# A change to a kernel

A Trainium2 kernel in Tile for eight cores. Each change is traced through the code before it is run; then its result is given, and at the end why.

## The reference

~~~python
import jax, jax.numpy as jnp
from jax import lax
import numpy as np
D_MODEL = 1024
BATCH = 1
SEQ = 1024
DEPTH = 1
HEAD_DIM = 128
HEADS_PER_GROUP = 4
DILATION_GROUPS = ((128, 1), (512, 4), (2048, 16))
N_GROUPS = 3
ATT_WIDTH = HEADS_PER_GROUP * HEAD_DIM
QKV_WIDTH = N_GROUPS * ATT_WIDTH
BAND_BLOCK = 128
LRU_WIDTH = D_MODEL
LRU_BLOCKS = 16
LRU_BLOCK_DIM = LRU_WIDTH // LRU_BLOCKS
CONV_WIDTH = 4
LRU_C = 8.0
N_BRANCHES = 2
NORM_EPS = 1e-6
NEG_INF = -1e30
SPLIT_SIZES = (QKV_WIDTH, QKV_WIDTH, QKV_WIDTH, ATT_WIDTH, LRU_WIDTH, LRU_WIDTH, N_BRANCHES * D_MODEL)
IN_WIDTH = 3 * QKV_WIDTH + ATT_WIDTH + 2 * LRU_WIDTH + N_BRANCHES * D_MODEL
kernel_name = "hybrid_dilated_attn_rglru_block"
def rms_norm(x, gain):
    xf = x.astype(jnp.float32)
    y = xf * lax.rsqrt(jnp.mean(xf * xf, axis=-1, keepdims=True) + NORM_EPS)
    return (y * gain.astype(jnp.float32)).astype(x.dtype)
def dilated_window_group(q, k, v, window, dilation):
    B, S, H, Dh = q.shape
    span = window // dilation
    L = S // dilation
    n_blk = -(-L // BAND_BLOCK)
    Lp = n_blk * BAND_BLOCK
    def to_sub(t):
        t = t.astype(jnp.float32).reshape(B, L, dilation, H, Dh).transpose(0, 2, 1, 3, 4)
        return jnp.pad(t, ((0, 0), (0, 0), (0, Lp - L), (0, 0), (0, 0)))
    def band(t):
        t = jnp.pad(to_sub(t), ((0, 0), (0, 0), (BAND_BLOCK, 0), (0, 0), (0, 0)))
        t = t.reshape(B, dilation, n_blk + 1, BAND_BLOCK, H, Dh)
        return jnp.concatenate([t[:, :, :-1], t[:, :, 1:]], axis=3)
    qs = to_sub(q).reshape(B, dilation, n_blk, BAND_BLOCK, H, Dh)
    kb = band(k)
    vb = band(v)
    s = jnp.einsum('brnqhd,brnkhd->brnhqk', qs, kb) * (Dh ** -0.5)
    qi = jnp.arange(BAND_BLOCK)[:, None] + BAND_BLOCK
    ki = jnp.arange(2 * BAND_BLOCK)[None, :]
    dist = qi - ki
    key_pos = jnp.arange(n_blk)[:, None, None] * BAND_BLOCK + ki[None] - BAND_BLOCK
    valid = (dist >= 0) & (dist <= span) & (key_pos >= 0)
    s = jnp.where(valid[None, None, :, None], s, NEG_INF)
    m = jnp.max(s, axis=-1)
    p = jnp.exp(s - m[..., None])
    l = jnp.sum(p, axis=-1)
    m = jnp.swapaxes(m, -1, -2)
    l = jnp.swapaxes(l, -1, -2)
    o = jnp.einsum('brnhqk,brnkhd->brnqhd', p, vb) / l[..., None]
    def from_sub(t):
        t = t.reshape((B, dilation, Lp) + t.shape[4:])[:, :, :L]
        t = jnp.swapaxes(t, 1, 2)
        return t.reshape((B, S) + t.shape[3:])
    return from_sub(o), from_sub(m), from_sub(l)
def dilated_attention(q, k, v):
    B, S, _ = q.shape
    shp = (B, S, N_GROUPS, HEADS_PER_GROUP, HEAD_DIM)
    qg, kg, vg = q.reshape(shp), k.reshape(shp), v.reshape(shp)
    outs, maxes, dens = [], [], []
    for g, (window, dilation) in enumerate(DILATION_GROUPS):
        o, m, l = dilated_window_group(qg[:, :, g], kg[:, :, g], vg[:, :, g], window, dilation)
        outs.append(o)
        maxes.append(m)
        dens.append(l)
    o = jnp.stack(outs, 0)
    m = jnp.stack(maxes, 0)
    l = jnp.stack(dens, 0)
    wgt = l * jnp.exp(m - jnp.max(m, axis=0, keepdims=True))
    o = jnp.sum(wgt[..., None] * o, axis=0) / jnp.sum(wgt, axis=0)[..., None]
    return o.reshape(B, S, ATT_WIDTH).astype(q.dtype)
def causal_depthwise_conv(u, w, b):
    S = u.shape[1]
    up = jnp.pad(u, ((0, 0), (CONV_WIDTH - 1, 0), (0, 0)))
    y = b
    for j in range(CONV_WIDTH):
        y = y + up[:, CONV_WIDTH - 1 - j: CONV_WIDTH - 1 - j + S] * w[j]
    return y
def rg_lru(u, w_rg, b_rg, w_ig, b_ig, lru_lambda):
    B, S, _ = u.shape
    uf = u.astype(jnp.float32)
    ub = uf.reshape(B, S, LRU_BLOCKS, LRU_BLOCK_DIM)
    r = jax.nn.sigmoid(jnp.einsum('bshi,hij->bshj', ub, w_rg.astype(jnp.float32)).reshape(B, S, LRU_WIDTH) + b_rg.astype(jnp.float32))
    i = jax.nn.sigmoid(jnp.einsum('bshi,hij->bshj', ub, w_ig.astype(jnp.float32)).reshape(B, S, LRU_WIDTH) + b_ig.astype(jnp.float32))
    log_a = -LRU_C * r * jax.nn.softplus(-lru_lambda.astype(jnp.float32))
    a = jnp.exp(log_a)
    xin = jnp.sqrt(-jnp.expm1(2.0 * log_a)) * (i * uf)
    def combine(left, right):
        a1, b1 = left
        a2, b2 = right
        return a1 * a2, a2 * b1 + b2
    _, h = lax.associative_scan(combine, (a, xin), axis=1)
    return h.astype(u.dtype)
def hybrid_layer(x, c, w_mod, b_mod, g_pre, w_in, conv_w, conv_b, w_rg, b_rg, w_ig, b_ig,
                 lru_lambda, w_pa, w_pb, w_o, g_post):
    mod = jax.nn.silu(c) @ w_mod + b_mod
    shift, scale, gate = jnp.split(mod[:, None, :], 3, axis=-1)
    h = rms_norm(x, g_pre) * (1 + scale) + shift
    proj = h @ w_in
    split_at = [int(v) for v in np.cumsum(SPLIT_SIZES)[:-1]]
    q, k, v, g_att, u, g_lru, merge = jnp.split(proj, split_at, axis=-1)
    y_a = (dilated_attention(q, k, v) * jax.nn.silu(g_att)) @ w_pa
    u = causal_depthwise_conv(u, conv_w, conv_b)
    y_b = (rg_lru(u, w_rg, b_rg, w_ig, b_ig, lru_lambda) * jax.nn.silu(g_lru)) @ w_pb
    gate_a, gate_b = jnp.split(jax.nn.sigmoid(merge), N_BRANCHES, axis=-1)
    out = (gate_a * y_a + gate_b * y_b) @ w_o
    return x + gate * rms_norm(out, g_post)
def setup_float32(seed: int = 0) -> dict:
    key = jax.random.key(0)
    ks = jax.random.split(key, 20)
    f32 = jnp.float32
    nrm = lambda k, shape, s: jax.random.normal(k, shape, f32) * s
    u = jax.random.uniform(ks[13], (DEPTH, LRU_WIDTH), f32, 0.9, 0.999)
    a_base = u ** (1.0 / LRU_C)
    lru_lambda = jnp.log(a_base) - jnp.log1p(-a_base)
    return {
        "x": nrm(ks[0], (BATCH, SEQ, D_MODEL), 1.0),
        "c": nrm(ks[1], (BATCH, D_MODEL), 1.0),
        "w_mod": nrm(ks[2], (DEPTH, D_MODEL, 3 * D_MODEL), 0.5 * D_MODEL ** -0.5),
        "b_mod": nrm(ks[3], (DEPTH, 3 * D_MODEL), 0.01),
        "g_pre": 1.0 + nrm(ks[4], (DEPTH, D_MODEL), 0.05),
        "w_in": nrm(ks[5], (DEPTH, D_MODEL, IN_WIDTH), D_MODEL ** -0.5),
        "conv_w": nrm(ks[6], (DEPTH, CONV_WIDTH, LRU_WIDTH), CONV_WIDTH ** -0.5),
        "conv_b": nrm(ks[7], (DEPTH, LRU_WIDTH), 0.01),
        "w_rg": nrm(ks[8], (DEPTH, LRU_BLOCKS, LRU_BLOCK_DIM, LRU_BLOCK_DIM), LRU_BLOCK_DIM ** -0.5),
        "b_rg": nrm(ks[9], (DEPTH, LRU_WIDTH), 0.01),
        "w_ig": nrm(ks[10], (DEPTH, LRU_BLOCKS, LRU_BLOCK_DIM, LRU_BLOCK_DIM), LRU_BLOCK_DIM ** -0.5),
        "b_ig": nrm(ks[11], (DEPTH, LRU_WIDTH), 0.01),
        "lru_lambda": lru_lambda,
        "w_pa": nrm(ks[14], (DEPTH, ATT_WIDTH, D_MODEL), ATT_WIDTH ** -0.5),
        "w_pb": nrm(ks[15], (DEPTH, LRU_WIDTH, D_MODEL), LRU_WIDTH ** -0.5),
        "w_o": nrm(ks[16], (DEPTH, D_MODEL, D_MODEL), D_MODEL ** -0.5),
        "g_post": 1.0 + nrm(ks[17], (DEPTH, D_MODEL), 0.05),
    }
def reference_float32(x, c, w_mod, b_mod, g_pre, w_in, conv_w, conv_b, w_rg, b_rg, w_ig, b_ig,
              lru_lambda, w_pa, w_pb, w_o, g_post):
    for layer in range(DEPTH):
        x = hybrid_layer(x, c, w_mod[layer], b_mod[layer], g_pre[layer], w_in[layer],
                         conv_w[layer], conv_b[layer], w_rg[layer], b_rg[layer],
                         w_ig[layer], b_ig[layer], lru_lambda[layer], w_pa[layer],
                         w_pb[layer], w_o[layer], g_post[layer])
    return x
_drawn_inputs = setup_float32
def setup_float32(seed=0):
    import zlib
    import numpy as np
    out = dict(_drawn_inputs(seed))
    spreads = {}
    factors = {'b_mod': 4.248,
     'g_pre': 3.398,
     'conv_b': 6.839,
     'b_rg': 64.0,
     'b_ig': 58.432,
     'g_post': 4.083}
    for name, (base, spread) in spreads.items():
        noise = np.random.default_rng([zlib.crc32(name.encode()), seed]).standard_normal(out[name].shape)
        drawn = base * np.exp(spread * noise) if base else spread * noise
        out[name] = __import__('jax').numpy.asarray(drawn.astype(out[name].dtype))
    for name, factor in factors.items():
        out[name] = (out[name] * factor).astype(out[name].dtype)
    return out
def setup_inputs():
    return {k: jnp.asarray(v).astype(jnp.bfloat16) for k, v in setup_float32(0).items()}
def reference(**inputs):
    out = reference_float32(**{k: v.astype(jnp.float32) for k, v in inputs.items()})
    return jax.tree.map(lambda v: v.astype(jnp.bfloat16), out)
~~~

## The kernel

This version passes the check below.

~~~python
import concourse.bass as bass
from concourse.libnrt import PhysicalAddress, get_dma_mask_from_physical, logical_to_physical_core_id
from concourse import mybir
F32 = mybir.dt.float32
BF = mybir.dt.bfloat16
AF = mybir.ActivationFunctionType
ALU = mybir.AluOpType
AX = mybir.AxisListType
MESH = ("core_a", "core_b", "hbm")
GROUPS = [list(range(8))]
NEG = -1.0e30
EPS = 1e-6
SCALE = 128.0 ** -0.5
def input_shard_spec():
    return {
        "w_mod": (None, None, MESH),
        "b_mod": (None, MESH),
        "conv_w": (None, None, MESH),
        "conv_b": (None, MESH),
        "w_rg": (None, MESH, None, None),
        "w_ig": (None, MESH, None, None),
        "b_rg": (None, MESH),
        "b_ig": (None, MESH),
        "lru_lambda": (None, MESH),
    }
def kernel(tc, ins, outs):
    nc = tc.nc
    out = outs[0]
    x = ins["x"][0]
    w_in = ins["w_in"][0]
    w_mod = ins["w_mod"][0]
    from contextlib import ExitStack
    with ExitStack() as es:
        es.enter_context(nc.allow_low_precision(reason="bf16 activations"))
        es.enter_context(nc.allow_non_contiguous_dma(reason="weight column slices"))
        dpool = es.enter_context(tc.tile_pool(name="dpool", bufs=1, space=bass.MemoryType.DRAM))
        cst = es.enter_context(tc.sbuf_pool(name="cst", bufs=1))
        wp = es.enter_context(tc.sbuf_pool(name="wp", bufs=1))
        act = es.enter_context(tc.sbuf_pool(name="act", bufs=1))
        tmp = es.enter_context(tc.sbuf_pool(name="tmp", bufs=2))
        ps = es.enter_context(tc.psum_pool(name="ps", bufs=6))
        pacc = es.enter_context(tc.psum_pool(name="pacc", bufs=1))
        E = mybir.EngineType
        es.enter_context(tc.manual_schedule(engines={E.PE, E.Activation, E.DVE, E.Pool, E.SP}))
        def bank(name="mm"):
            return ps.tile([128, 512], F32, tag="bank", name=name)
        c_sb = cst.tile([128, 8], BF, name="c_sb")
        nc.sync.dma_start(out=c_sb[:], in_=ins["c"][0].rearrange("(p k) -> p k", k=8))
        wmod_sb = wp.tile([128, 8, 384], BF, name="wmod_sb", tag="wmod")
        nc.sync.dma_start(out=wmod_sb[:], in_=w_mod.rearrange("(p k) c -> p k c", k=8))
        bmod_sb = cst.tile([1, 384], BF, name="bmod_sb")
        gp8 = cst.tile([8, 128], BF, name="gp8")
        rank_sp = nc.sync.partition_id()
        head = rank_sp // 2
        par_sp = rank_sp % 2
        xv = x.rearrange("(t i two) d -> two t i d", i=128, two=2)
        x_sb = []
        for t in range(4):
            if t % 2 == 0:
                xp = act.tile([128, 2, 1024], BF, name=f"x_{t}", tag=f"x{t}")
            xt = xp[:, t % 2]
            nc.sync.dma_start(out=xt, in_=xv[bass.ds(par_sp, 1), t, :, :].rearrange("o i d -> (o i) d"))
            x_sb.append(xt)
            if t == 1:
                nc.sync.dma_start(out=bmod_sb[:], in_=ins["b_mod"][:, :])
                nc.sync.dma_start(out=gp8[:], in_=ins["g_pre"][0].rearrange("(k p) -> k p", p=128))
        wv = w_in.rearrange("(k p) c -> p k c", p=128)
        def load_cols(name, idx_expr, hold=False, tag=None):
            t = wp.tile([128, 8, 128], BF, name=name, tag=tag or name)
            if hold:
                nc.gpsimd.memset(t[0:1, 0, 0:1], 0.0)
            nc.sync.dma_start(out=t[:], in_=wv[:, :, bass.ds(idx_expr * 128, 128)])
            return t
        nc.scalar.preload_act_table_set("natural_log_exp_and_others")
        ident = cst.tile([128, 128], BF, name="ident")
        nc.gpsimd.memset(ident[:], 1.0)
        nc.gpsimd.affine_select(
            out=ident[:], in_=ident[:], compare_op=ALU.is_equal, fill=0.0, base=0, pattern=[[-1, 128]], channel_multiplier=1
        )
        identf = cst.tile([128, 128], F32, name="identf")
        nc.gpsimd.tensor_copy(identf[:], ident[:])
        ones_bf = cst.tile([128, 128], BF, name="ones_bf")
        nc.vector.memset(ones_bf[:], 1.0)
        zero = cst.tile([128, 384], BF, name="zero")
        nc.vector.memset(zero[:], 0.0)
        epst = cst.tile([128, 1], F32, name="epst")
        nc.vector.memset(epst[:], EPS)
        u_sb = act.tile([128, 1028], F32, name="u_sb")
        nc.vector.memset(u_sb[:, 0:4], 0.0)
        wgate = cst.tile([128, 2, 128], BF, name="wgate")
        nc.vector.memset(wgate[:], 0.0)
        gp24 = cst.tile([24, 128], BF, name="gp24")
        nc.vector.memset(gp24[:], 0.0)
        modall = cst.tile([24, 128], F32, name="modall")
        hT_oth = act.tile([128, 8, 512], BF, name="hT_oth", tag="hTo")
        kv_oth = act.tile([128, 1024], BF, name="kv_oth")
        gR = act.tile([128, 8, 256], BF, name="gR")
        lruR = act.tile([128, 8, 128], BF, name="lruR")
        attR = act.tile([128, 8, 64], BF, name="attR")
        es2 = es.enter_context(ExitStack())
        cc = es2.enter_context(
            tc.collective(
                replica_groups=GROUPS, sems=8,
                shared_outs=[modall[:], hT_oth[:], kv_oth[:], gR[:], lruR[:], attR[:]],
            )
        )
        se = cst.tile([128, 3, 8], F32, name="se")
        nc.scalar.activation(out=se[:, 0], in_=c_sb[:], func=AF.Exp, scale=-1.0)
        nc.vector.tensor_scalar(out=se[:, 1], in0=se[:, 0], scalar1=1e30, scalar2=1.0, op0=ALU.min, op1=ALU.add)
        nc.vector.reciprocal(out=se[:, 2], in_=se[:, 1])
        sc_bf = cst.tile([128, 8], BF, name="sc_bf")
        nc.vector.tensor_mul(out=sc_bf[:], in0=se[:, 2], in1=c_sb[:])
        warm = bank("warm")
        for i_ in range(12):
            nc.tensor.matmul(warm[:, 0:384], lhsT=ones_bf[:], rhs=zero[:], start=True, stop=True)
        pmod = bank("pmod")
        for k in range(8):
            nc.tensor.matmul(pmod[0:1, 0:384], lhsT=sc_bf[:, k : k + 1], rhs=wmod_sb[:, k], start=(k == 0), stop=(k == 7))
        for i_ in range(5):
            nc.tensor.matmul(warm[:, 0:384], lhsT=ones_bf[:], rhs=zero[:], start=True, stop=True)
        modrow = cst.tile([1, 384], F32, name="modrow")
        nc.vector.tensor_add(out=modrow[:], in0=pmod[0:1, 0:384], in1=bmod_sb[:])
        inc = cc.remote_dma_broadcast_einops(
            modall[:], modrow[:], remote_sem=cc.sems[0], repeat="R o (w f) -> S (R o w) f", sizes={"w": 3}
        )
        cc.wait_inc(cc.sems[0], inc, acquire=[modall[:]])
        w_q, w_k, w_v = {}, {}, {}
        w_k[0] = load_cols("wk0", head + 12, hold=True)
        w_v[0] = load_cols("wv0", head + 24)
        w_q[0] = load_cols("wq0", head)
        w_u = load_cols("wu", rank_sp + 40)
        lrows = cst.tile([8, 128], BF, name="lrows")
        nc.sync.dma_start(out=lrows[0:4, :], in_=ins["conv_w"][0])
        for i_, nm in enumerate(("conv_b", "b_rg", "b_ig", "lru_lambda")):
            nc.sync.dma_start(out=lrows[4 + i_ : 5 + i_, :], in_=ins[nm][:, :])
        ss = tmp.tile([128, 4], F32, name="ss")
        ssb = tmp.tile([128, 4], F32, name="ssb")
        ls = tmp.tile([128, 4], F32, name="ls")
        rs = tmp.tile([128, 4], F32, name="rs")
        def sumsq_act(t, lo, hi):
            junk = tmp.tile([128, 1024], BF, name="junk", tag="junk", bufs=2)
            nc.scalar.activation(out=junk[:, 0 : hi - lo], in_=x_sb[t][:, lo:hi], func=AF.Square, accum_out=ss[:, t : t + 1])
        def sumsq_dve(t, lo, hi):
            junk = tmp.tile([128, 512], BF, name="junkd", bufs=1)
            nc.vector.scalar_tensor_tensor(
                out=junk[:, 0 : hi - lo], in0=x_sb[t][:, lo:hi], scalar=1.0, in1=x_sb[t][:, lo:hi], op0=ALU.mult,
                op1=ALU.mult, accum_out=ssb[:, t : t + 1],
            )
        def rstd(lo, hi):
            nc.scalar.activation(out=ls[:, lo:hi], in_=ss[:, lo:hi], func=AF.Ln, scale=1.0 / 1024, bias=epst[:])
            nc.scalar.activation(out=rs[:, lo:hi], in_=ls[:, lo:hi], func=AF.Exp, scale=-0.5)
        sumsq_act(0, 0, 1024)
        sumsq_dve(1, 0, 512)
        sumsq_act(1, 512, 1024)
        nc.vector.tensor_add(out=ss[:, 1:2], in0=ss[:, 1:2], in1=ssb[:, 1:2])
        rstd(0, 2)
        sumsq_dve(2, 512, 1024)
        sumsq_act(2, 0, 512)
        pcol = bank("pcol")
        nc.tensor.matmul(pcol[:, 0:8], lhsT=gp8[:], rhs=ident[0:8, 0:8], start=True, stop=True)
        pmt = bank("pmt")
        nc.tensor.matmul(pmt[:, 0:24], lhsT=modall[:], rhs=identf[0:24, 0:24], start=True, stop=True)
        pmv = pmt[:, 0:24].rearrange("p (w r) -> p w r", w=3)
        for i_ in range(4):
            nc.tensor.matmul(warm[:, 0:384], lhsT=ones_bf[:], rhs=zero[:], start=True, stop=True)
        gcol = cst.tile([128, 8], F32, name="gcol")
        nc.vector.tensor_copy(gcol[:], pcol[:, 0:8])
        shift = cst.tile([128, 8], F32, name="shift")
        gs = cst.tile([128, 8], F32, name="gs")
        nc.vector.tensor_copy(shift[:], pmv[:, 0])
        nc.vector.scalar_tensor_tensor(out=gs[:], in0=pmv[:, 1], scalar=1.0, in1=gcol[:], op0=ALU.add, op1=ALU.mult)
        hT_own = act.tile([128, 8, 512], BF, name="hT_own", tag="hTw")
        diags = [tmp.tile([128, 128], BF, name="dg", bufs=4) for _ in range(4)]
        def diag(t, eng):
            eng.tensor_scalar(out=diags[t][:], in0=ident[:], scalar1=rs[:, t : t + 1], scalar2=None, op0=ALU.mult)
        def transposes(th):
            for k2 in range(4):
                pt = bank("pt")
                for k in (2 * k2, 2 * k2 + 1):
                    o = 256 * (k % 2)
                    for t in range(2):
                        nc.tensor.matmul(
                            pt[:, o + 128 * t : o + 128 * t + 128], lhsT=x_sb[2 * th + t][:, 128 * k : 128 * k + 128],
                            rhs=diags[2 * th + t][:], start=True, stop=True,
                        )
                if th == 0 and k2 == 2:
                    diag(3, nc.vector)
                for k in (2 * k2, 2 * k2 + 1):
                    o = 256 * (k % 2)
                    dst = hT_own[:, k, 256 * th : 256 * th + 256]
                    if k2 % 2 == 0:
                        nc.vector.tensor_scalar(
                            out=dst, in0=pt[:, o : o + 256], scalar1=gs[:, k : k + 1], scalar2=shift[:, k : k + 1],
                            op0=ALU.mult, op1=ALU.add,
                        )
                    else:
                        nc.scalar.activation(
                            out=dst, in_=pt[:, o : o + 256], func=AF.Identity, scale=gs[:, k : k + 1], bias=shift[:, k : k + 1]
                        )
        diag(0, nc.vector)
        diag(1, nc.vector)
        sumsq_dve(3, 512, 1024)
        sumsq_act(3, 0, 512)
        nc.vector.tensor_add(out=ss[:, 2:4], in0=ss[:, 2:4], in1=ssb[:, 2:4])
        rstd(2, 4)
        diag(2, nc.gpsimd)
        transposes(0)
        transposes(1)
        hTs = (hT_own, hT_oth)
        def proj(w, half, name):
            p = bank(name)
            for k in range(8):
                nc.tensor.matmul(p[:], lhsT=w[:, k], rhs=hTs[half][:, k], start=(k == 0), stop=(k == 7))
            return p
        def vproj(g, name):
            p = bank(name)
            for b in range(4):
                for k in range(8):
                    hk = hT_own[:, k]
                    l = hk[:, 128 * b : 128 * b + 128] if g == 0 else gorder(hk, 1)[:, b // 2, b % 2]
                    nc.tensor.matmul(p[:, 128 * b : 128 * b + 128], lhsT=l, rhs=w_v[g][:, k], start=(k == 0), stop=(k == 7))
            return p
        def gorder(ap, g):
            if g == 1:
                return ap.rearrange("p (b i s) -> p s b i", b=2, s=2)
            if g == 2:
                return ap.rearrange("p (l m e) -> p m e l", m=4, e=2)
            return ap
        def gshape(ap, g):
            if g == 1:
                return ap.rearrange("p (s b i) -> p s b i", b=2, s=2)
            if g == 2:
                return ap.rearrange("p (m e l) -> p m e l", m=4, e=2)
            return ap
        kv_own = act.tile([128, 1024], BF, name="kv_own")
        p = bank("pk0")
        pv = bank("pv0")
        for th in range(2):
            for k in range(8):
                nc.tensor.matmul(
                    p[:, 256 * th : 256 * th + 256], lhsT=w_k[0][:, k], rhs=hT_own[:, k, 256 * th : 256 * th + 256],
                    start=(k == 0), stop=(k == 7),
                )
            for b in range(2 * th, 2 * th + 2):
                for k in range(8):
                    nc.tensor.matmul(
                        pv[:, 128 * b : 128 * b + 128], lhsT=hT_own[:, k, 128 * b : 128 * b + 128], rhs=w_v[0][:, k],
                        start=(k == 0), stop=(k == 7),
                    )
        nc.vector.tensor_copy(kv_own[:, 0:512], p[:])
        nc.scalar.activation(out=kv_own[:, 512:1024], in_=pv[:], func=AF.Copy)
        for arm in tc.SwitchCoreId([mybir.EngineType.Pool], n=128):
            dst = PhysicalAddress.from_phys(logical_to_physical_core_id(arm.logical ^ 1, arm.node_id_4), node_id=arm.node_id_4)
            to = dict(pid=dst.pnc, routing_id=dst.rid, dma_engine_mask=get_dma_mask_from_physical(arm.pa.phys, dst.phys))
            for i_ in range(2):
                cc.remote_dma(hT_oth[:, 4 * i_ : 4 * i_ + 4], hT_own[:, 4 * i_ : 4 * i_ + 4], remote_sem=cc.sems[1], **to)
        cc.wait_inc(cc.sems[1], 32, acquire=[hT_oth[:]])
        w_q[1] = load_cols("wq1", head + 4, hold=True)
        w_k[1] = load_cols("wk1", head + 16)
        w_q[2] = load_cols("wq2", head + 8)
        w_k[2] = load_cols("wk2", head + 20)
        for n_, nm in enumerate(("w_rg", "w_ig")):
            for b_ in range(2):
                nc.sync.dma_start(
                    out=wgate[64 * b_ : 64 * b_ + 64, n_, 64 * b_ : 64 * b_ + 64], in_=ins[nm][0, b_]
                )
        for arm in tc.SwitchCoreId([mybir.EngineType.Pool], n=128):
            dst = PhysicalAddress.from_phys(logical_to_physical_core_id(arm.logical ^ 1, arm.node_id_4), node_id=arm.node_id_4)
            to = dict(pid=dst.pnc, routing_id=dst.rid, dma_engine_mask=get_dma_mask_from_physical(arm.pa.phys, dst.phys))
            cc.remote_dma(kv_oth[:], kv_own[:], remote_sem=cc.sems[2], **to)
        cc.wait_inc(cc.sems[2], 16, acquire=[kv_oth[:]])
        w_v[1] = load_cols("wv1", head + 28, hold=True)
        w_v[2] = load_cols("wv2", head + 32)
        w_g = load_cols("wg", rank_sp + 48)
        w_ga = load_cols("wga", head + 36)
        w_m = wp.tile([128, 8, 256], BF, name="wm")
        nc.sync.dma_start(out=w_m[:], in_=wv[:, :, bass.ds(rank_sp * 256 + 7168, 256)])
        wpb_sb = wp.tile([128, 8, 1024], BF, name="wpb_sb")
        nc.sync.dma_start(out=wpb_sb[:], in_=ins["w_pb"][0].rearrange("(k p) c -> p k c", p=128))
        wpa_sb = wp.tile([128, 4, 1024], BF, name="wpa_sb")
        nc.sync.dma_start(out=wpa_sb[:], in_=ins["w_pa"][0].rearrange("(k p) c -> p k c", p=128))
        nc.sync.dma_start(out=gp24[16:24, :], in_=ins["g_post"][0].rearrange("(k p) -> k p", p=128))
        wo_sb = wp.tile([128, 8, 1024], BF, name="wo_sb")
        nc.sync.dma_start(out=wo_sb[:], in_=ins["w_o"][0].rearrange("(k p) c -> p k c", p=128))
        xo_sb = cst.tile([128, 1024], BF, name="xo_sb")
        nc.sync.dma_start(
            out=xo_sb[:], in_=x.rearrange("(s p) d -> s p d", p=128)[bass.ds(rank_sp, 1), :, :].rearrange("o p d -> (o p) d")
        )
        rank = nc.partition_id()
        par = rank % 2
        oth = 1 - par
        def sel(t, base, step, cm, n=128, src=None):
            nc.gpsimd.affine_select(
                out=t, in_=t if src is None else src, compare_op=ALU.is_ge, fill=NEG, base=base,
                pattern=step if isinstance(step, list) else [[step, n]], channel_multiplier=cm,
            )
        mB = cst.tile([128, 5, 128], BF, name="mB")
        sel(mB[:, 0], 0, 1, -1, src=zero[:, :128])
        sel(mB[:, 0], 64, -1, 1)
        sel(mB[:, 1], -64, -1, 1, src=zero[:, :128])
        sel(mB[:, 2], 0, 1, -1, src=zero[:, :128])
        sel(mB[:, 3], 0, -1, 1, src=zero[:, :128])
        sel(mB[:, 4], 0, 1, -1, src=zero[:, :128])
        sel(mB[:, 4, 64:128], -64, [[0, 64]], 1)
        mBo2 = cst.tile([128, 2, 2, 128], BF, name="mBo2")
        for v in range(2):
            sel(mBo2[:, v, 0], -(1 - v), 1, -1, src=zero[:, :128])
            sel(mBo2[:, v, 0], 64 - v, -1, 1)
            sel(mBo2[:, v, 1], -(64 + v), -1, 1, src=zero[:, :128])
        mBo = cst.tile([128, 2, 128], BF, name="mBo")
        nc.gpsimd.tensor_copy(mBo[:].unsqueeze(1), mBo2[:, bass.ds(par, 1)])
        mA0 = cst.tile([128, 2, 192], BF, name="mA0")
        mAo2 = cst.tile([128, 2, 192], BF, name="mAo2")
        sel(mA0[:, 0], 0, 1, -1, 192, src=zero[:, :192])
        sel(mA0[:, 0], 64, -1, 1, 192)
        for v in range(2):
            sel(mAo2[:, v], -v, 1, -1, 192, src=zero[:, :192])
            sel(mAo2[:, v], 63 + v, -1, 1, 192)
        nc.gpsimd.tensor_copy(mA0[:, 1:2], mAo2[:, bass.ds(par, 1)])
        mA0f = cst.tile([128, 2, 128], BF, name="mA0f")
        nc.gpsimd.tensor_copy(mA0f[:], mA0[:, :, 64:192])
        mA1 = cst.tile([128, 384], BF, name="mA1")
        sel(mA1[:, 0:128], 0, -1, 1, src=zero[:, :128])
        sel(mA1[:, 128:256], 0, 1, -1, src=zero[:, :128])
        sel(mA1[:, 256:384], 0, -1, 1, src=zero[:, :128])
        mA2 = cst.tile([128, 128], BF, name="mA2")
        sel(mA2[:], 0, -1, 1, src=zero[:, :128])
        sel(mA2[:, 0:64], 63, [[0, 64]], -1)
        qT, kT = {}, {}
        qT[0] = act.tile([128, 512], BF, name="qT0")
        p = proj(w_q[0], 0, "pq0")
        nc.scalar.activation(out=qT[0][:], in_=p[:], func=AF.Copy)
        plc = bank("plc")
        nc.tensor.matmul(plc[:, 0:8], lhsT=lrows[:], rhs=ident[0:8, 0:8], start=True, stop=True)
        lcol = cst.tile([128, 8], F32, name="lcol")
        nc.vector.tensor_copy(lcol[:], plc[:, 0:8])
        hb = cst.tile([128, 2], F32, name="hb")
        nc.vector.tensor_scalar(out=hb[:], in0=lcol[:, 5:7], scalar1=0.5, scalar2=None, op0=ALU.mult)
        spt = cst.tile([128, 6], F32, name="spt")
        lam = lcol[:, 7:8]
        nc.vector.tensor_scalar(out=spt[:, 0:1], in0=lam, scalar1=-1.0, scalar2=0.0, op0=ALU.mult, op1=ALU.max)
        nc.scalar.activation(out=spt[:, 1:2], in_=lam, func=AF.Abs)
        nc.scalar.activation(out=spt[:, 2:3], in_=spt[:, 1:2], func=AF.Exp, scale=-1.0)
        nc.scalar.activation(out=spt[:, 3:4], in_=spt[:, 2:3], func=AF.Ln, bias=1.0)
        nc.vector.tensor_add(out=spt[:, 4:5], in0=spt[:, 0:1], in1=spt[:, 3:4])
        zc = cst.tile([128, 4], F32, name="zc")
        for i_, m_ in enumerate((4.0, -4.0, -8.0)):
            nc.vector.tensor_scalar(out=zc[:, i_ : i_ + 1], in0=spt[:, 4:5], scalar1=m_, scalar2=None, op0=ALU.mult)
        nc.scalar.preload_act_table_set("exp_and_others")
        uview = u_sb[:, 4:1028].rearrange("p (j two) -> p two j", two=2)
        for half in range(2):
            p = proj(w_u, half, "pu")
            nc.scalar.activation(
                out=uview[:, bass.ds(par if half == 0 else oth, 1), :], in_=p[:].unsqueeze(1), func=AF.Copy
            )
        uc = act.tile([128, 1024], F32, name="uc")
        nc.vector.tensor_scalar(
            out=uc[:], in0=u_sb[:, 4:1028], scalar1=lcol[:, 0:1], scalar2=lcol[:, 4:5], op0=ALU.mult, op1=ALU.add
        )
        for j in range(1, 4):
            nc.vector.scalar_tensor_tensor(
                out=uc[:], in0=u_sb[:, 4 - j : 1028 - j], scalar=lcol[:, j : j + 1], in1=uc[:], op0=ALU.mult, op1=ALU.add
            )
        uc_bf = act.tile([128, 1024], BF, name="uc_bf")
        nc.gpsimd.tensor_copy(uc_bf[:], uc[:])
        kT[0] = (kv_own[:, 0:512], kv_oth[:, 0:512])
        mt = act.tile([128, 12], F32, name="mt")
        def masked_max(col, scores, mask, w):
            jk = tmp.tile([128, 384], F32, name="jk")
            nc.vector.tensor_tensor_reduce(
                out=jk[:, 0:w], in0=scores, in1=mask, scale=-1.0, scalar=3.0e38, op0=ALU.add, op1=ALU.min,
                accum_out=mt[:, col : col + 1],
            )
        for g in (1, 2):
            qT[g] = act.tile([128, 512], BF, name=f"qT{g}")
            p = proj(w_q[g], 0, f"pq{g}")
            nc.scalar.activation(out=gshape(qT[g][:], g), in_=gorder(p[:], g), func=AF.Copy)
            kT[g] = act.tile([128, 512], BF, name=f"kT{g}")
            p = proj(w_k[g], 0, f"pk{g}")
            nc.scalar.activation(out=gshape(kT[g][:], g), in_=gorder(p[:], g), func=AF.Copy)
            if g == 1:
                for b in range(4):
                    pa = bank("pa0")
                    w = 192 if b else 128
                    for e in range(2):
                        lo = 128 * b + 128 - w
                        nc.tensor.matmul(
                            pa[:, e * w : e * w + w], lhsT=qT[0][:, 128 * b : 128 * b + 128], rhs=kT[0][e][:, lo : lo + w],
                            start=True, stop=True,
                        )
                    if b:
                        masked_max(b, pa[:, 0:384], mA0[:].rearrange("p e c -> p (e c)"), 384)
                    else:
                        masked_max(0, pa[:, 0:256], mA0f[:].rearrange("p e c -> p (e c)"), 256)
        tr = act.tile([128, 1024], F32, name="tr", tag="tr")
        ti = act.tile([128, 1024], F32, name="ti")
        for n_, t_ in enumerate((tr, ti)):
            for hh in range(2):
                p = bank("pri")
                nc.tensor.matmul(p[:], lhsT=wgate[:, n_], rhs=uc_bf[:, 512 * hh : 512 * hh + 512], start=True, stop=True)
                nc.scalar.activation(
                    out=t_[:, 512 * hh : 512 * hh + 512], in_=p[:], func=AF.Tanh, scale=0.5, bias=hb[:, n_ : n_ + 1]
                )
        av = act.tile([128, 1024], F32, name="av", tag="x0")
        a2 = act.tile([128, 1024], F32, name="a2", tag="x2")
        nc.scalar.activation(out=av[:], in_=tr[:], func=AF.Exp, scale=zc[:, 1:2], bias=zc[:, 1:2])
        nc.scalar.activation(out=a2[:], in_=tr[:], func=AF.Exp, scale=zc[:, 2:3], bias=zc[:, 2:3])
        nc.scalar.activation(out=tr[:], in_=tr[:], func=AF.Tanh, scale=zc[:, 0:1], bias=zc[:, 0:1])
        for s in range(2):
            pa = bank("pa1")
            o = 256 * s
            nc.tensor.matmul(pa[:, 0:128], lhsT=qT[1][:, o : o + 128], rhs=kT[1][:, o : o + 128], start=True, stop=True)
            nc.tensor.matmul(pa[:, 128:384], lhsT=qT[1][:, o + 128 : o + 256], rhs=kT[1][:, o : o + 256], start=True, stop=True)
            masked_max(4 + 2 * s, pa[:, 0:128], mA1[:, 0:128], 128)
            masked_max(5 + 2 * s, pa[:, 128:384], mA1[:, 128:384], 256)
        pa = bank("pa2")
        for m in range(4):
            sl = slice(128 * m, 128 * m + 128)
            nc.tensor.matmul(pa[:, sl], lhsT=qT[2][:, sl], rhs=kT[2][:, sl], start=True, stop=True)
        for m in range(4):
            masked_max(8 + m, pa[:, 128 * m : 128 * m + 128], mA2[:], 128)
        mtb = act.tile([128, 12], BF, name="mtb")
        nc.vector.tensor_copy(mtb[:], mt[:])
        nc.vector.scalar_tensor_tensor(out=ti[:], in0=ti[:], scalar=1.0, in1=uc[:], op0=ALU.add, op1=ALU.mult)
        v_1 = act.tile([128, 4, 128], BF, name="v_1")
        p = vproj(1, "pv1")
        nc.scalar.activation(out=v_1[:].rearrange("p b c -> p (b c)"), in_=p[:], func=AF.Copy)
        pm = [bank("pm") for _ in range(3)]
        for g in range(3):
            for b in range(4):
                i_ = 4 * g + b
                if g == 0:
                    o = pm[0][:, 128 * b : 128 * b + 128]
                elif g == 1:
                    o = gorder(pm[1][:], 1)[:, b // 2, b % 2]
                else:
                    o = gorder(pm[2][:], 2)[:, b]
                nc.tensor.matmul(
                    o, lhsT=mtb[:, i_ : i_ + 1].broadcast_to([128, 128]),
                    rhs=ident[:] if g < 2 else ident[:].rearrange("p (e l) -> p e l", e=2), start=True, stop=True,
                )
        n1 = tmp.tile([128, 512], F32, name="n1", tag="t512", bufs=3)
        n0 = tmp.tile([128, 512], F32, name="n0", tag="t512", bufs=3)
        nc.vector.tensor_copy(n0[:], pm[0][:])
        nc.vector.tensor_tensor(out=n1[:], in0=pm[1][:], in1=n0[:], op=ALU.min)
        negM = act.tile([128, 512], BF, name="negM")
        nc.vector.tensor_tensor(out=negM[:], in0=pm[2][:], in1=n1[:], op=ALU.min)
        nc.vector.scalar_tensor_tensor(out=tr[:], in0=a2[:], scalar=1.0, in1=tr[:], op0=ALU.add, op1=ALU.mult)
        v_2 = act.tile([128, 4, 128], BF, name="v_2")
        PT = wp.tile([128, 24, 128], BF, name="PT", tag="wmod")
        v_own0 = kv_own[:, 512:1024].rearrange("p (b c) -> p b c", b=4)
        v_oth0 = kv_oth[:, 512:1024].rearrange("p (b c) -> p b c", b=4)
        k0, k1, k2 = kT[0], kT[1], kT[2]
        sets = [
            (mB[:, 0], 0, [(k0[0][:, 128 * b : 128 * b + 128], b, v_own0[:, b]) for b in range(4)]),
            (mBo[:, 0], 0, [(k0[1][:, 128 * b : 128 * b + 128], b, v_oth0[:, b]) for b in range(4)]),
            (mB[:, 1], 0, [(k0[0][:, 128 * b - 128 : 128 * b], b, v_own0[:, b - 1]) for b in range(1, 4)]),
            (mBo[:, 1], 0, [(k0[1][:, 128 * b - 128 : 128 * b], b, v_oth0[:, b - 1]) for b in range(1, 4)]),
            (mB[:, 2], 1, [(k1[:, 128 * b : 128 * b + 128], b, v_1[:, b]) for b in range(4)]),
            (mB[:, 3], 1, [(k1[:, 256 * s : 256 * s + 128], 2 * s + 1, v_1[:, 2 * s]) for s in range(2)]),
            (mB[:, 4], 2, [(k2[:, 128 * b : 128 * b + 128], b, v_2[:, b]) for b in range(4)]),
        ]
        def cols_of(ap, g, bl):
            if g == 0:
                return ap[:, 128 * bl[0] : 128 * (bl[-1] + 1)]
            v = gorder(ap, g)
            if g == 1 and len(bl) == 2:
                return v[:, :, 1, :]
            return v
        pt_off, mms = [], []
        base = 0
        for mask, g, tl in sets:
            n = len(tl)
            bl = [t[1] for t in tl]
            mm = tmp.tile([128, 4, 128], BF, name="mm", bufs=7)
            nv = cols_of(negM[:], g, bl)
            if g == 0:
                nc.vector.tensor_tensor(
                    out=mm[:, 0:n], in0=mask.unsqueeze(1).broadcast_to([128, n, 128]),
                    in1=nv.rearrange("p (n q) -> p n q", q=128), op=ALU.add,
                )
            elif g == 1 and n == 4:
                nc.gpsimd.tensor_tensor(
                    out=mm[:].rearrange("p (s b) q -> p s b q", b=2),
                    in0=mask.unsqueeze(1).unsqueeze(1).broadcast_to([128, 2, 2, 128]), in1=nv, op=ALU.add,
                )
            elif g == 1:
                nc.gpsimd.tensor_tensor(
                    out=mm[:, 0:2], in0=mask.unsqueeze(1).broadcast_to([128, 2, 128]), in1=nv, op=ALU.add,
                )
            else:
                nc.gpsimd.tensor_tensor(
                    out=mm[:].rearrange("p m (e l) -> p m e l", e=2),
                    in0=mask.rearrange("p (e l) -> p e l", e=2).unsqueeze(1).broadcast_to([128, 4, 2, 64]), in1=nv, op=ALU.add,
                )
            mms.append(mm)
            pt_off.append(base)
            base += n
        p = proj(w_v[2], 0, "pv2")
        vT2 = act.tile([128, 512], BF, name="vT2")
        nc.scalar.activation(out=gshape(vT2[:], 2), in_=gorder(p[:], 2), func=AF.Copy)
        nc.scalar.activation(out=tr[:], in_=tr[:], func=AF.Sqrt, scale=0.25)
        hs = a2
        nc.vector.tensor_mul(out=ti[:], in0=ti[:], in1=tr[:])
        nc.vector.tensor_tensor_scan(out=hs[:], data0=av[:], data1=ti[:], initial=0.0, op0=ALU.mult, op1=ALU.add)
        gsl = act.tile([128, 1024], F32, name="gsl")
        gview = gsl[:].rearrange("p (j two) -> p two j", two=2)
        for half in range(2):
            p = proj(w_g, half, "pg")
            tg = tmp.tile([128, 512], F32, name="tg", tag="t512", bufs=3)
            nc.scalar.activation(out=tg[:], in_=p[:], func=AF.Tanh, scale=0.5)
            nc.vector.scalar_tensor_tensor(
                out=gview[:, bass.ds(par if half == 0 else oth, 1), :], in0=tg[:].unsqueeze(1), scalar=1.0,
                in1=p[:].unsqueeze(1), op0=ALU.add, op1=ALU.mult,
            )
        def score_set(si):
            mask, g, tl = sets[si]
            n = len(tl)
            pb = bank("pb")
            for i_, (kt, b, _) in enumerate(tl):
                nc.tensor.matmul(
                    pb[:, 128 * i_ : 128 * i_ + 128], lhsT=kt, rhs=qT[g][:, 128 * b : 128 * b + 128], start=True, stop=True,
                )
            sm = tmp.tile([128, 512], F32, name="sm", tag="t512", bufs=3)
            nc.vector.tensor_add(
                out=sm[:, 0 : 128 * n], in0=pb[:, 0 : 128 * n], in1=mms[si][:, 0:n].rearrange("p n q -> p (n q)")
            )
            nc.scalar.activation(
                out=PT[:, pt_off[si] : pt_off[si] + n].rearrange("p t q -> p (t q)"), in_=sm[:, 0 : 128 * n], func=AF.Exp,
                scale=SCALE,
            )
        p = proj(w_ga, 0, "pga")
        tga = tmp.tile([128, 512], F32, name="tga", tag="t512", bufs=3)
        nc.scalar.activation(out=tga[:], in_=p[:], func=AF.Tanh, scale=0.5)
        sga = act.tile([128, 512], F32, name="sga")
        nc.vector.scalar_tensor_tensor(out=sga[:], in0=tga[:], scalar=1.0, in1=p[:], op0=ALU.add, op1=ALU.mult)
        p2 = bank("pvt")
        for b in range(4):
            nc.tensor.matmul(
                p2[:, 128 * b : 128 * b + 128], lhsT=vT2[:, 128 * b : 128 * b + 128], rhs=ident[:], start=True, stop=True
            )
        nc.scalar.activation(out=v_2[:].rearrange("p b c -> p (b c)"), in_=p2[:], func=AF.Copy)
        lruS = act.tile([128, 8, 128], BF, name="lruS")
        nc.vector.scalar_tensor_tensor(
            out=lruS[:].rearrange("p s t -> p (s t)"), in0=hs[:], scalar=0.5, in1=gsl[:], op0=ALU.mult, op1=ALU.mult
        )
        inc = cc.remote_dma_broadcast_einops(lruR[:], lruS[:], remote_sem=cc.sems[3], rearrange="R p S f -> S p R f")
        cc.wait_inc(cc.sems[3], inc, acquire=[lruR[:]])
        gS = act.tile([128, 8, 2, 64, 2], BF, name="gS")
        for n_ in range(2):
            for half in range(2):
                for si in ((0, 1), (2, 3), (4, 5, 6), ())[2 * n_ + half]:
                    score_set(si)
                if n_ == 1 and half == 1:
                    ps0 = tmp.tile([128, 4, 128], BF, name="ps0", bufs=1)
                    nc.gpsimd.tensor_add(out=ps0[:], in0=PT[:, 0:4], in1=PT[:, 4:8])
                    nc.gpsimd.tensor_add(out=ps0[:, 1:4], in0=ps0[:, 1:4], in1=PT[:, 8:11])
                    nc.gpsimd.tensor_add(out=ps0[:, 1:4], in0=ps0[:, 1:4], in1=PT[:, 11:14])
                p = proj(w_m[:, :, 128 * n_ : 128 * n_ + 128], half, "pm_")
                nc.scalar.activation(
                    out=gS[:, :, n_, :, bass.ds(par if half == 0 else oth, 1)].rearrange("p s j o -> p s (j o)"),
                    in_=p[:].rearrange("p (s j) -> p s j", s=8), func=AF.Tanh, scale=0.5,
                )
        inc = cc.remote_dma_broadcast_einops(
            gR[:], gS[:].rearrange("p s a j t -> p s (a j t)"), remote_sem=cc.sems[4], rearrange="R p S f -> S p R f"
        )
        cc.wait_inc(cc.sems[4], inc, acquire=[gR[:]])
        nc.scalar.preload_act_table_set("natural_log_exp_and_others")
        o_acc = pacc.tile([128, 512], F32, name="o_acc", tag="acc0")
        l_acc = pacc.tile([128, 512], F32, name="l_acc", tag="acc1")
        for si, (mask, g, tl) in enumerate(sets):
            n = len(tl)
            for i_, (_, b, vt) in enumerate(tl):
                if g == 0:
                    o = o_acc[:, 128 * b : 128 * b + 128]
                elif g == 1:
                    o = gorder(o_acc[:], 1)[:, b // 2, b % 2]
                else:
                    o = gorder(o_acc[:], 2)[:, b]
                r = PT[:, pt_off[si] + i_]
                nc.tensor.matmul(
                    o, lhsT=vt, rhs=r if g < 2 else r.rearrange("p (e l) -> p e l", e=2),
                    start=(si == 0 and i_ == 0), stop=(si == len(sets) - 1 and i_ == n - 1), skip_group_check=True,
                )
        lsets = [(ps0[:], 0, range(4))] + [
            (PT[:, pt_off[si] : pt_off[si] + len(sets[si][2])], sets[si][1], [t[1] for t in sets[si][2]]) for si in (4, 5, 6)
        ]
        for si, (rhs, g, bl) in enumerate(lsets):
            nc.tensor.matmul(
                cols_of(l_acc[:], g, bl), lhsT=ones_bf[:],
                rhs=rhs if g < 2 else rhs.rearrange("p m (e l) -> p m e l", e=2),
                start=(si == 0), stop=(si == 3), skip_group_check=True,
            )
        ln_l = tmp.tile([128, 512], F32, name="ln_l", tag="t512", bufs=3)
        nc.scalar.activation(out=ln_l[:], in_=l_acc[:], func=AF.Ln, scale=2.0)
        rl = tmp.tile([128, 512], F32, name="rl", tag="t512", bufs=3)
        nc.scalar.activation(out=rl[:], in_=ln_l[:], func=AF.Exp, scale=-1.0)
        nc.scalar.preload_act_table_set("abs_reciprocal_sqrt_and_small")
        nc.vector.tensor_mul(out=rl[:], in0=rl[:], in1=sga[:])
        attS = act.tile([128, 8, 64], BF, name="attS")
        nc.vector.tensor_mul(out=attS[:].rearrange("p s j -> p (s j)"), in0=o_acc[:], in1=rl[:])
        inc = cc.remote_dma_broadcast_einops(attR[:], attS[:], remote_sem=cc.sems[5], rearrange="R p S f -> S p R f")
        cc.wait_inc(cc.sems[5], inc, acquire=[attR[:]])
        ggr = cst.tile([24, 128], F32, name="ggr")
        nc.vector.tensor_mul(out=ggr[:], in0=modall[:], in1=gp24[:])
        ggd = dpool.tile([8, 128], F32, name="ggd")
        nc.sync.dma_start(out=ggd[:], in_=ggr[16:24, :])
        gg = act.tile([128, 1024], F32, name="gg", tag="gsl")
        nc.sync.dma_start(out=gg[:], in_=ggd[:].rearrange("k p -> (k p)").unsqueeze(0).broadcast_to([128, 1024]))
        mg = act.tile([128, 8, 128], BF, name="mg", tag="kv_own")
        gRv = gR[:].rearrange("p r (a t) -> p (r a) t", a=2)
        ybs = []
        for hh in range(2):
            pb_ = bank("pyb")
            for c4 in range(4):
                c = 4 * hh + c4
                for k in range(8):
                    nc.tensor.matmul(
                        pb_[:, 128 * c4 : 128 * c4 + 128], lhsT=wpb_sb[:, k, 128 * c : 128 * c + 128], rhs=lruR[:, k],
                        start=(k == 0), stop=(k == 7),
                    )
            yb = tmp.tile([128, 4, 128], F32, name="yb", bufs=2)
            nc.vector.scalar_tensor_tensor(
                out=yb[:], in0=gRv[:, 8 + 4 * hh : 12 + 4 * hh], scalar=1.0, in1=pb_[:].rearrange("p (c t) -> p c t", c=4),
                op0=ALU.add, op1=ALU.mult,
            )
            ybs.append(yb)
        for hh in range(2):
            pa_ = bank("pya")
            for c4 in range(4):
                c = 4 * hh + c4
                for k in range(4):
                    nc.tensor.matmul(
                        pa_[:, 128 * c4 : 128 * c4 + 128], lhsT=wpa_sb[:, k, 128 * c : 128 * c + 128],
                        rhs=attR[:, 2 * k : 2 * k + 2].rearrange("p r j -> p j r"), start=(k == 0), stop=(k == 3),
                    )
            yas = []
            for q2 in range(2):
                ya = tmp.tile([128, 2, 128], F32, name="ya", bufs=3)
                nc.vector.scalar_tensor_tensor(
                    out=ya[:], in0=gRv[:, 4 * hh + 2 * q2 : 4 * hh + 2 * q2 + 2], scalar=1.0,
                    in1=pa_[:].rearrange("p (c t) -> p c t", c=4)[:, 2 * q2 : 2 * q2 + 2], op0=ALU.add, op1=ALU.mult,
                )
                yas.append(ya)
            for q2 in range(2):
                nc.vector.tensor_add(
                    out=mg[:, 4 * hh + 2 * q2 : 4 * hh + 2 * q2 + 2], in0=yas[q2][:], in1=ybs[hh][:, 2 * q2 : 2 * q2 + 2]
                )
        NQ = 4
        W = 1024 // NQ
        og = act.tile([128, 1024], F32, name="og", tag="tr")
        fs = cst.tile([128, 4], F32, name="fs")
        fb = cst.tile([128, 4], F32, name="fb")
        po = [bank("po") for _ in range(NQ)]
        for cs in ((0, 1), (2, 3), (4, 5, 6, 7)):
            for n_ in range(NQ):
                for c in cs:
                    nc.tensor.matmul(
                        po[n_][:, 0:W], lhsT=mg[:, c], rhs=wo_sb[:, c, W * n_ : W * n_ + W], start=(c == 0), stop=(c == 7)
                    )
        for n_ in range(NQ):
            sl = slice(W * n_, W * n_ + W)
            junk2 = tmp.tile([128, W], BF, name="junk2", tag="junk", bufs=2)
            nc.scalar.activation(out=junk2[:], in_=po[n_][:, 0:W], func=AF.Square, accum_out=fs[:, n_ : n_ + 1])
            if n_ < NQ - 1:
                nc.vector.tensor_scalar(
                    out=fb[:, n_ : n_ + 1], in0=fs[:, n_ : n_ + 1], scalar1=1.0 / 1024,
                    scalar2=4.0 * EPS if n_ == 0 else fb[:, n_ - 1 : n_], op0=ALU.mult, op1=ALU.add,
                )
            nc.vector.tensor_mul(out=og[:, sl], in0=po[n_][:, 0:W], in1=gg[:, sl])
        nc.scalar.activation(
            out=fb[:, 3:4], in_=fs[:, 3:4], func=AF.Abs_reciprocal_sqrt, scale=1.0 / 1024, bias=fb[:, 2:3]
        )
        ysend = [act.tile([128, 512], BF, name=f"ysend{n_}") for n_ in range(2)]
        yb0 = act.tile([128, 2, 8, W], BF, name="yall0", tag="hTo")
        yb1 = act.tile([128, 2, 8, W], BF, name="yall1", tag="hTw")
        yall = [yb0[:, 0], yb0[:, 1], yb1[:, 0], yb1[:, 1]]
        for n_ in range(NQ):
            sl = slice(W * n_, W * n_ + W)
            nc.vector.scalar_tensor_tensor(
                out=ysend[n_ // 2][:, W * (n_ % 2) : W * (n_ % 2) + W], in0=og[:, sl], scalar=fb[:, 3:4], in1=xo_sb[:, sl],
                op0=ALU.mult, op1=ALU.add,
            )
        es2.close()
        with tc.collective(replica_groups=GROUPS, shared_outs=[yb0[:], yb1[:]], sems=NQ, stream="out") as cc2:
            for arm in tc.SwitchCoreId([mybir.EngineType.Pool], n=128):
                me = arm.logical % 8
                dst = PhysicalAddress.from_phys(logical_to_physical_core_id(arm.logical - me, arm.node_id_4), node_id=arm.node_id_4)
                mask = get_dma_mask_from_physical(arm.pa.phys, dst.phys)
                if me == 0:
                    cc2.wait_entry_barrier(synchronizes=[yb0[:], yb1[:]])
                for n_ in range(NQ if me else 0):
                    cc2.remote_dma(
                        yall[n_][:, me], ysend[n_ // 2][:, W * (n_ % 2) : W * (n_ % 2) + W], remote_sem=cc2.sems[n_], pid=dst.pnc, routing_id=dst.rid,
                        dma_engine_mask=mask,
                    )
            ov = out[0].rearrange("(s p) d -> p s d", p=128)
            with tc.If(rank == 0):
                for n_ in range(2):
                    nc.sync.dma_start(out=ov[:, 0, 512 * n_ : 512 * n_ + 512], in_=ysend[n_][:])
                for n_ in range(NQ):
                    cc2.wait_inc(cc2.sems[n_], 3 * 16 + 4 * 8, acquire=[yall[n_]])
                    nc.sync.dma_start(out=ov[:, 1:8, W * n_ : W * n_ + W], in_=yall[n_][:, 1:8])
~~~

## The check

Each version is built for the chip and then run in the instruction-level simulator with its race detector on. The run must end, and the outputs must be finite and agree with the reference within bounds. A version can fail by a data race, a semaphore race, a deadlock, NaN or inf, wrong values, a read of memory that it has not written, or a refusal by the build. The simulator fills memory that was never written with NaN and refuses most reads of bytes that still belong to an earlier tile. Tile gives a tile its slot at its first write; tiles of one tag take their slots in the order in which the code first writes them, while other ready work may be reordered; a deadlock over slots is found when the kernel is built.

## Change 1, to the kernel above

~~~diff
--- before.py
+++ after.py
@@ -152,10 +152,10 @@
         sumsq_act(0, 0, 1024)
         sumsq_dve(1, 0, 512)
         sumsq_act(1, 512, 1024)
+        sumsq_act(2, 0, 512)
         nc.vector.tensor_add(out=ss[:, 1:2], in0=ss[:, 1:2], in1=ssb[:, 1:2])
+        sumsq_dve(2, 512, 1024)
         rstd(0, 2)
-        sumsq_dve(2, 512, 1024)
-        sumsq_act(2, 0, 512)
         pcol = bank("pcol")
         nc.tensor.matmul(pcol[:, 0:8], lhsT=gp8[:], rhs=ident[0:8, 0:8], start=True, stop=True)
         pmt = bank("pmt")
@@ -164,11 +164,6 @@
         for i_ in range(4):
             nc.tensor.matmul(warm[:, 0:384], lhsT=ones_bf[:], rhs=zero[:], start=True, stop=True)
         gcol = cst.tile([128, 8], F32, name="gcol")
-        nc.vector.tensor_copy(gcol[:], pcol[:, 0:8])
-        shift = cst.tile([128, 8], F32, name="shift")
-        gs = cst.tile([128, 8], F32, name="gs")
-        nc.vector.tensor_copy(shift[:], pmv[:, 0])
-        nc.vector.scalar_tensor_tensor(out=gs[:], in0=pmv[:, 1], scalar=1.0, in1=gcol[:], op0=ALU.add, op1=ALU.mult)
         hT_own = act.tile([128, 8, 512], BF, name="hT_own", tag="hTw")
         diags = [tmp.tile([128, 128], BF, name="dg", bufs=4) for _ in range(4)]
         def diag(t, eng):
@@ -197,11 +192,16 @@
                         nc.scalar.activation(
                             out=dst, in_=pt[:, o : o + 256], func=AF.Identity, scale=gs[:, k : k + 1], bias=shift[:, k : k + 1]
                         )
-        diag(0, nc.vector)
+        diag(0, nc.gpsimd)
         diag(1, nc.vector)
         sumsq_dve(3, 512, 1024)
         sumsq_act(3, 0, 512)
         nc.vector.tensor_add(out=ss[:, 2:4], in0=ss[:, 2:4], in1=ssb[:, 2:4])
+        nc.vector.tensor_copy(gcol[:], pcol[:, 0:8])
+        shift = cst.tile([128, 8], F32, name="shift")
+        gs = cst.tile([128, 8], F32, name="gs")
+        nc.vector.tensor_copy(shift[:], pmv[:, 0])
+        nc.vector.scalar_tensor_tensor(out=gs[:], in0=pmv[:, 1], scalar=1.0, in1=gcol[:], op0=ALU.add, op1=ALU.mult)
         rstd(2, 4)
         diag(2, nc.gpsimd)
         transposes(0)
@@ -556,6 +556,11 @@
                     nc.gpsimd.tensor_add(out=ps0[:], in0=PT[:, 0:4], in1=PT[:, 4:8])
                     nc.gpsimd.tensor_add(out=ps0[:, 1:4], in0=ps0[:, 1:4], in1=PT[:, 8:11])
                     nc.gpsimd.tensor_add(out=ps0[:, 1:4], in0=ps0[:, 1:4], in1=PT[:, 11:14])
+                    ps1 = tmp.tile([128, 512], BF, name="ps1", bufs=1)
+                    nc.vector.tensor_copy(gorder(ps1[:], 2), PT[:, 20:24].rearrange("p m (e l) -> p m e l", e=2))
+                    pg1 = PT[:, 14:18].rearrange("p (s b) q -> p s b q", b=2)
+                    nc.vector.tensor_add(out=pg1[:, :, 1], in0=pg1[:, :, 1], in1=PT[:, 18:20])
+                    nc.vector.tensor_add(out=gorder(ps1[:], 1), in0=gorder(ps1[:], 1), in1=pg1)
                 p = proj(w_m[:, :, 128 * n_ : 128 * n_ + 128], half, "pm_")
                 nc.scalar.activation(
                     out=gS[:, :, n_, :, bass.ds(par if half == 0 else oth, 1)].rearrange("p s j o -> p s (j o)"),
@@ -582,15 +587,8 @@
                     o, lhsT=vt, rhs=r if g < 2 else r.rearrange("p (e l) -> p e l", e=2),
                     start=(si == 0 and i_ == 0), stop=(si == len(sets) - 1 and i_ == n - 1), skip_group_check=True,
                 )
-        lsets = [(ps0[:], 0, range(4))] + [
-            (PT[:, pt_off[si] : pt_off[si] + len(sets[si][2])], sets[si][1], [t[1] for t in sets[si][2]]) for si in (4, 5, 6)
-        ]
-        for si, (rhs, g, bl) in enumerate(lsets):
-            nc.tensor.matmul(
-                cols_of(l_acc[:], g, bl), lhsT=ones_bf[:],
-                rhs=rhs if g < 2 else rhs.rearrange("p m (e l) -> p m e l", e=2),
-                start=(si == 0), stop=(si == 3), skip_group_check=True,
-            )
+        nc.tensor.matmul(l_acc[:], lhsT=ones_bf[:], rhs=ps1[:], start=True, stop=False)
+        nc.tensor.matmul(l_acc[:], lhsT=ones_bf[:], rhs=ps0[:].rearrange("p b q -> p (b q)"), start=False, stop=True)
         ln_l = tmp.tile([128, 512], F32, name="ln_l", tag="t512", bufs=3)
         nc.scalar.activation(out=ln_l[:], in_=l_acc[:], func=AF.Ln, scale=2.0)
         rl = tmp.tile([128, 512], F32, name="rl", tag="t512", bufs=3)
~~~

### Trace

1. The hunks in order.
 - Hunk 1: `sumsq_act(2, 0, 512)` and `sumsq_dve(2, 512, 1024)` move ahead of `rstd(0, 2)`. It touches `ss`, `ssb`, and the tags `junk` (bufs=2) and `junkd` (bufs=1).
 - Hunk 2: the writes of `gcol`, `shift` and `gs` leave their place after the `pmt` matmul. The `gcol` tile call stays.
 - Hunk 3: `diag(0, ...)` goes from Vector to GpSimd. The `gcol`/`shift`/`gs` block comes back after the add on `ss[:, 2:4]`. It reads the banks `pcol` and `pmt`.
 - Hunk 4: a new tile `ps1` [128, 512] BF, bufs=1. A copy, an in-place add into part of `PT` and a further add, all on Vector.
 - Hunk 5: the four `l_acc` matmuls become two, over `ps1` and `ps0`.

2. Hunk 1, by engine. ScalarE now runs Square(0), Square(1), Square(2), then Ln and Exp on columns 0:2. VectorE runs `sumsq_dve(1)`, the add on column 1, then `sumsq_dve(2)`. Does an add read a partial sum too early? `ss[:, 1:2]` needs `sumsq_act(1)` and `ssb[:, 1:2]` needs `sumsq_dve(1)`; both are written above it. Column 2 of each tile is next used by the add on `ss[:, 2:4]`, after `sumsq_dve(3)` and `sumsq_act(3)`. The third `junk` takes the slot of the first, whose sole user is the same ScalarE queue. The input `x_sb[2]` comes from the SP loads, which wait on nothing here. The hunk reorders only.

3. Hunks 2 and 3, names. `transposes` uses `gs` and `shift` as enclosing locals. They are bound before the call `transposes(0)`, so the late assignment serves. `gcol` exists from its tile call and is first written by `nc.vector.tensor_copy(gcol[:], pcol[:, 0:8])`, ahead of its read in `gs`.

4. Hunks 2 and 3, banks. Question: do the later reads of `pcol` and `pmt` block the six slots of tag `bank`? First writes run warm, pmod, pcol, pmt, pt, pt, then the third pt needs a released slot. The first reuse is of pmod, read by `modrow`; then warm, whose last matmuls precede the pt matmuls on TensorE; then pcol and pmt, read by the moved block. That block sits on VectorE before anything of `transposes`. It depends on `modall` through the `pmt` matmul only, and that arrival depends on the `modrow` broadcast, issued earlier. No cycle forms.

5. Hunk 3, `diag(0, nc.gpsimd)`. Operands are `ident` (SBUF bf16), `rs[:, 0:1]` (SBUF fp32) and `diags[0]` (SBUF bf16). The Trainium skill's PSUM page bars GpSimd from PSUM; none is touched here. Neighbours on Pool: the `modall` broadcast and wait and the `wk0` hold memset before it, `diag(2)` after it. `rs[:, 0:1]` is produced on ScalarE without any Pool result beyond these. The four `dg` tiles have four slots, so no reuse is involved. Both `diag(2)` and `diag(3)` follow `rstd(2, 4)`. Closed by `bufs=4` and the `rstd(0, 2)` line.

6. Hunk 4, timing of the inputs. The block runs at `n_ == 1 and half == 1`. Trips: (0,0) scores sets 0,1; (0,1) sets 2,3; (1,0) sets 4,5,6; (1,1) none. So all of `PT` is written by then. Set sizes 4,4,3,3,4,2,4 give `pt_off` = 0,4,8,11,14,18,20, total 24. Therefore `PT[:, 20:24]` is set 6, `PT[:, 14:18]` set 4, `PT[:, 18:20]` set 5.

7. Hunk 4, shapes. `gorder(ps1[:], 2)` is [128, 4, 2, 64] with element steps 2, 1, 8, and covers all 512 columns once; the source view is [128, 4, 2, 64]. `gorder(ps1[:], 1)` is [128, 2, 2, 128], with column 256b + 2i + s; `pg1` is [128, 2, 2, 128]. `pg1[:, :, 1]` is slots 15 and 17, [128, 2, 128], matching `PT[:, 18:20]`. Set 5 holds blocks `2 * s + 1`, that is 1 and 3, so the pairing is right for a denominator. Three free dims are formed on each side, all in SBUF bf16. Every byte of `ps1` is written by the copy before the add reads it. `ps1` adds 1 KiB per partition, a small growth.

8. Hunk 4, the write into `PT`. The line is `nc.vector.tensor_add(out=pg1[:, :, 1], in0=pg1[:, :, 1], in1=PT[:, 18:20])`. `pg1` is a view of `PT`, not a copy, so slot 15 becomes P15 + P18 and slot 17 becomes P17 + P19. Question: does anything later read slots 15 and 17 expecting the old contents? The unchanged `o_acc` loop comes after, with `r = PT[:, pt_off[si] + i_]`.
 - si=4, i_=0: slot 14 with `v_1[:, 0]`, unaltered.
 - si=4, i_=1: slot 15 with `v_1[:, 1]`, now v1·(P15 + P18).
 - si=4, i_=3: slot 17 with `v_1[:, 3]`, now v3·(P17 + P19).
 - si=5, i_=0: slot 18 with `v_1[:, 0]`; i_=1: slot 19 with `v_1[:, 2]`. These are still added once.
 The numerator gains v1·P18 and v3·P19, key weights of the preceding block multiplied by values of the current block.

9. Could the matmuls of step 8 read before the add? The add is earlier in code and writes bytes they read, so Tile places a dependency from the VectorE write to the TensorE read. The altered slots are read deterministically; it is no race. The GpSimd adds to `ps0` read slots 0 to 13 only, so they are untouched.

10. Size of the surplus. `mB[:, 3]` is kept where p − f ≥ 0, so set 5 carries 128 keys for the first query of a block down to 1 for the last, averaging about 64. That is near half of the group-1 keys for blocks 1 and 3, which are half of the tokens. The denominator does not contain the surplus twice, so the normalised output is not a rescaled right answer. `g_pre` is multiplied by 3.398, so scores are wide and the softmax is peaked; where the top key lies in set 5, a wrong value vector of full weight is added. The final term `gate * rms_norm(out, g_post)` with `g_post` times 4.083 carries this into the output at a size well above bf16 rounding.

11. Hunk 5. `l_acc` receives `ones · ps1` with `start=True` over 512 columns, then `ones · ps0` with `start=False` over the same 512 columns of one bank. The Trainium skill's PSUM page says a first matmul with the flag overwrites and a following one accumulates where the bit is set; every column is covered, so the sum is complete. `ps1` is in token order through both `gorder` views, and `ps0` in token order through its four blocks. The denominator is right up to bf16 rounding. `cols_of` keeps its use in the `mm` loop, and `lsets` has no other reader.

12. Weighing. The reordering, the bank order, the GpSimd diagonal and the new `l_acc` chain close. One certain fault remains: the in-place sum in `PT` slots 15 and 17, read again by the set-4 `o_acc` matmuls. The surplus is a product of finite numbers, divided by a positive denominator, so nothing in it makes NaN or inf. The forecast is finite output that misses the reference for tokens of group-1 blocks 1 and 3.

Verdict before the run: it gives wrong values (chance of passing: 4 in 100).

### Result

The version gave wrong values.

~~~text
AssertionError: relative error 1.551228e-01 > 2e-2
assert 0.15512276524645496 < 0.02
~~~

## Trying a fix

Step 8 found this fault: the in-place add through `pg1` changes `PT` slots 15 and 17, which the set-4 `o_acc` matmuls still read. The relative error 1.551228e-01 against the bound 2e-2 is its surplus. A repair can form the pair sum outside `PT`; adding both terms into `ps1` needs no new tile.

~~~diff
--- before.py
+++ after.py
@@ -560,6 +560,7 @@
                     nc.vector.tensor_copy(gorder(ps1[:], 2), PT[:, 20:24].rearrange("p m (e l) -> p m e l", e=2))
                     pg1 = PT[:, 14:18].rearrange("p (s b) q -> p s b q", b=2)
-                    nc.vector.tensor_add(out=pg1[:, :, 1], in0=pg1[:, :, 1], in1=PT[:, 18:20])
                     nc.vector.tensor_add(out=gorder(ps1[:], 1), in0=gorder(ps1[:], 1), in1=pg1)
+                    pg1b = gorder(ps1[:], 1)[:, :, 1]
+                    nc.vector.tensor_add(out=pg1b, in0=pg1b, in1=PT[:, 18:20])
                 p = proj(w_m[:, :, 128 * n_ : 128 * n_ + 128], half, "pm_")
                 nc.scalar.activation(
~~~

`PT` is now only read after the score sets, so the numerator is the one of the passing kernel. `pg1b` is [128, 2, 128], holding the columns of blocks 1 and 3, as `PT[:, 18:20]` does, so the denominator keeps each term once. No tile is added. What remains is one more bf16 rounding of `ps1` on half its columns, small against 2e-2, and any second fault that the wrong values hid. Chance of passing: 93 in 100.

The patched version passed the check.

The run confirms that with `PT` not written again after its exponentials the outputs agree within the bound; the patched version was not run on a chip. The patch cures the fault and keeps every hunk. It gives up only the exact order of rounding: blocks 1 and 3 of `ps1` are rounded to bf16 after group 1's own-block term and again after `PT[:, 18:20]`. A separate tile for the pair sum would also serve. No run tested hunks 1, 2, 3 or 5 alone.

## Why change 1 failed

The deciding rule comes from the code: a rearranged slice aliases its tile, so an add whose output is such a view rewrites those bytes of the tile for each later reader of them. Before the change, slots 0 to 13 of `PT` were summed into the separate tile `ps0`, and the `l_acc` matmuls only read slots 14 to 23 and added them in PSUM, so the value matmuls found the weights as the exponential had written them.

A chip would be harmed too: the fault is arithmetic in an ordered sequence, although no chip run is shown.

The trace in hindsight. The forecast was right, and for the real cause. Step 8 decided it, on the slots recounted in step 6. One false phrase: step 5 lists among the Pool neighbours "the `modall` broadcast and wait". The line `cc.wait_inc(cc.sems[0], inc, acquire=[modall[:]])` only declares a count and puts no wait on Pool at that place; this core's later accesses of `modall` wait. The point does not affect `diag(0, nc.gpsimd)`. The size in step 10 was an estimate from the mask: 129 keys per query in blocks 1 and 3, of which 64.5 on average come from set 5. The message confirms only that the error exceeds the bound. The patched version's pass, with the other hunks unchanged, settles in the simulator, for all of them together, the doubts of steps 2 to 5 and 11.

To carry over. When a partial sum is folded in place, directly or through a view, check every later reader of the bytes that it rewrites in the underlying tile. Here the softmax weights still had to feed the value matmuls after they had been summed for the denominator.
